# A change to a kernel

A Trainium2 kernel in raw Bass. Each change is traced through the code before it is run; then its result is given, and at the end why.

## The inputs

From the reference program:

~~~python
D_MODEL = 2048
BATCH = 1
SEQ = 256
DEPTH = 1
CHUNK = 64
D_MIX = D_MODEL
D_LRU = D_MIX // 2
D_POOL = D_MIX - D_LRU
LRU_HEADS = 16
LRU_HEAD_DIM = D_LRU // LRU_HEADS
CONV_WIDTH = 4
LRU_C = 8.0
POOL_WINDOWS = (2, 4, 8, 16)
POOL_GROUPS = len(POOL_WINDOWS)
POOL_GROUP_DIM = D_POOL // POOL_GROUPS
D_FF = ((8 * D_MODEL + 3 * 256 - 1) // (3 * 256)) * 256
N_MOD = 6
EPS = 1e-6
N_HEADS_MLA = 8
Q_LORA_RANK = 512
KV_LORA_RANK = 512
QK_NOPE_DIM = 128
QK_ROPE_DIM = 64
QK_HEAD_DIM = QK_NOPE_DIM + QK_ROPE_DIM
V_HEAD_DIM = 128
MLA_WIDTH = N_HEADS_MLA * V_HEAD_DIM
N_HEADS_SB = 8
SB_HEAD_DIM = 128
SB_WIDTH = N_HEADS_SB * SB_HEAD_DIM
D_FF_2 = -(-8 * D_MODEL // (3 * 256)) * 256
D_IN = Q_LORA_RANK + KV_LORA_RANK + QK_ROPE_DIM + 3 * SB_WIDTH + 2 * D_MODEL
Q_BLOCK = 128
ROPE_THETA = 10000.0
_drawn_inputs = setup_inputs
def setup_inputs(seed=0):
    out = dict(first_inputs(seed))
    for name, value in second_inputs(seed + 1).items():
        if name != "x":
            out[name + "_2"] = value
    return out
def setup_inputs(seed=0):
    import zlib
    import numpy as np
    out = dict(_drawn_inputs(seed))
    spreads = {}
    factors = {'g_norm_mix': 3.612,
     'b_conv': 4.468,
     'b_rg_a': 8.0,
     'b_rg_i': 8.0,
     'ls_pool': 2.705,
     'g_norm_ffn': 3.661,
     'g_norm1_2': 7.178,
     'g_norm2_2': 4.204,
     'g_q_latent_2': 8.0,
     'g_kv_latent_2': 8.0,
     'g_q_head_2': 8.0,
     'g_k_head_2': 8.0}
    for name, (base, spread) in spreads.items():
        noise = np.random.default_rng([zlib.crc32(name.encode()), seed]).standard_normal(out[name].shape)
        drawn = base * np.exp(spread * noise) if base else spread * noise
        out[name] = __import__('jax').numpy.asarray(drawn.astype(out[name].dtype))
    for name, factor in factors.items():
        out[name] = (out[name] * factor).astype(out[name].dtype)
    return out
~~~

## The kernel

This version passes the check below. Parts that the changes do not touch are left out, as marked.

~~~python
import numpy as np
from contextlib import ExitStack
import concourse.bass as bass
from concourse import mybir
F32 = mybir.dt.float32
F32R = mybir.dt.float32r
I32 = mybir.dt.int32
ALU = mybir.AluOpType
ACT = mybir.ActivationFunctionType
AX_X = mybir.AxisListType.X
T = 256
D = 2048
P = 128
KT = D // P
D_FF = 5632
LRU = 1024
HEADS = 8
EPS = 1e-6
COLS = 512
# ... lines 20 to 25 left out
COL = {}
# ... lines 27 to 38 left out
LAT = [("A", 8), ("B", 12), ("C", 16), ("A", 0), ("B", 4), ("A", 20), ("B", 24)]
# ... lines 40 to 42 left out
MERGED = (2, 3, 0, 1)
Q_WIN1, Q_LAT, Q_PROJ_B, Q_PROJ_A, Q_WOUT2 = 0, 4, 6, 8, 10
NATIVE = ((0, 24), (2 * U_WOUT1, 2 * U_FFN1))
def native_before(s):
    return sum(max(0, min(s, last) - first) for first, last in NATIVE)
ADA_OUT, ADA_2 = 4 * 16 + 40, 10 * 16
def ada_slot(at):
    if at < 4 * 16:
        return at % 8
    if at < ADA_OUT or at >= ADA_2:
        return at % 4
# ... lines 54 to 60 stand in the diff
          (3, 2), (3, 3), (3, 0), (3, 1)]
W_OUT1_PAIR = "BACB"
PIECES = [(0, 0), (1, 0), (0, 1), (1, 1), (2, 0), (2, 1), (3, 0), (3, 1)]
DOWN_LAST = [(0, 0), (0, 1), (1, 0), (1, 1), (0, 2), (1, 2), (0, 3), (1, 3)]
RING3 = ((2 * U_FFN1, 2 * U_WIN2 + 30), (2 * U_WOUT2 + 8, 2 * N_UNITS))
def ring(s):
    if s < 26:
        return s % 2, s
    for first, last in RING3:
        if first <= s < last:
# ... lines 71 to 76 left out
        self.at, self.start, self.per, self.turn = 0, 0, 0, None
# ... lines 78 to 81 left out
        self.at, self.per = self.start + self.per * turns, 0
    def value(self, more=0, times=1, over=1):
        n = (self.at + more) // over * times
        if not self.per:
            return n
        assert self.per % over == 0
        return self.turn * (self.per // over * times) + n
# ... lines 89 to 91 left out
        self.A, self.B, self.C = Count(), Count(), Count()
        self.ada, self.ada_group = Count(), Count()
        self.gate, self.hid = Count(), Count()
        self.quad, self.chain = Count(), Count()
# ... lines 96 to 110 left out
def build(nc, x, c_rows, positions, rows_src, weights, ada_w, base_const, att_const, rg_a, rg_i, w_pool, out):
    w_in, w_out, w_gate, w_up, w_down, w_in2, w_uq, w_ukv, w_pa, w_pb, w_out2, w_ffin2, w_ffout2 = weights
    with ExitStack() as ctx:
# ... lines 114 to 130 left out
        X = place("X", [P, 2, D])
# ... lines 132 to 144 left out
        PRM = place("PRM", [P, BLOCKS * P])
        MOD = place("MOD", [P, 192])
        BASE = place("BASE", [P, N_BASE])
        CA = place("CA", [P, 32])
        MC = place("MC", [P, 16])
        SM = place("SM", [P, 64])
# ... lines 151 to 154 left out
        yt = yf.rearrange("p (a b) -> p a b", a=2)
        ident, ones = BASE[:, IDENT:IDENT + P], BASE[:, ONES:ONES + P]
        tiles = lambda a, n: rf[:, a * T:(a + n) * T]
        ADA = [tiles(64 + 4 * i, 4) for i in range(4)] + [tiles(n, 4) for n in (4, 8, 12, 40)]
# ... lines 159 to 177 left out
        XT = [quad_of(16 + 4 * q) for q in range(4)]
        XP = [tiles(16 + 4 * n, 4).rearrange("p (a b) -> p a b", a=2) for n in range(2)]
        x_hat_of = lambda k: tiles(0, 16).rearrange("p (a b) -> p a b", a=2) if k == 1 else yt
# ... lines 181 to 191 left out
        RS1, TOTAL = SM[:, 48:50], SM[:, 56:58]
# ... lines 193 to 199 left out
        gf_row = next(src for block_at, r, n, c0, c1, src in rows_src if (block_at * P + r, n) == (gf_at, KT))\
            .rearrange("(o r) n -> o (r n)", o=1)
        sem = lambda n: ctx.enter_context(nc.semaphore(n))
        raw_in = [sem(f"raw_in{i}") for i in range(4)]
# ... lines 204 to 213 stand in the diff
            sem(n) for n in ("mix_w", "base_in", "c_in", "con_in", "pos_in", "rows_in", "x_rows"))
        c_t, prm_t, prm_ready, praw_zero, cact = (
            sem(n) for n in ("c_t", "prm_t", "prm_ready", "praw_zero", "cact"))
        sq_ready, ms_ready, rt_ready = (sem(n) for n in ("sq_ready", "ms_ready", "rt_ready"))
        x_step, x_gained, gf_in = sem("x_step"), sem("x_gained"), sem("gf_in")
        row_mm, row_ev, row_out, gt_row = sem("row_mm"), sem("row_ev"), sem("row_out"), sem("gt_row")
        gate_done, up_done, hid_t, hid_hi, hid_lo = (
            sem(n) for n in ("gate_done", "up_done", "hid_t", "hid_hi", "hid_lo"))
        conv_step, lam_done, c8_done, rg_mm, rg_sig, a_done, tanh_done, gelu_done, m2_done, root_done = (
            sem(n) for n in ("conv_step", "lam_done", "c8_done", "rg_mm", "rg_sig", "a_done", "tanh_done",
                             "gelu_done", "m2_done", "root_done"))
        conv_first, ix_done = sem("conv_first"), sem("ix_done")
        bands, pooled_mm, pooled, pool_mm, pool_ev = (
            sem(n) for n in ("bands", "pooled_mm", "pooled", "pool_mm", "pool_ev"))
        lat_sq, lat_ss, lat_ms, lat_rt, lat_ev, ang_done, trig_done = (
            sem(n) for n in ("lat_sq", "lat_ss", "lat_ms", "lat_rt", "lat_ev", "ang_done", "trig_done"))
        z_mm, z_dve, z_act, sp_done, u_mm, w_dve, a_act, y_mm, y_ev = (
            sem(n) for n in ("z_mm", "z_dve", "z_act", "sp_done", "u_mm", "w_dve", "a_act", "y_mm", "y_ev"))
        hd_sq, hd_ss, hd_ms, hd_rt, rope_in, rope_swap, hd_scaled = (
            sem(n) for n in ("hd_sq", "hd_ss", "hd_ms", "hd_rt", "rope_in", "rope_swap", "hd_scaled"))
        s_mm, s_dve, p_act, p_dve, pt_mm, pt_ev, o_mm, o_ev = (
            sem(n) for n in ("s_mm", "s_dve", "p_act", "p_dve", "pt_mm", "pt_ev", "o_mm", "o_ev"))
        s_out = sem("s_out")
        tiny_set = sem("tiny_set")
        m_turned = sem("m_turned")
# ... lines 239 to 241 left out
        def _(sp):
            c = Counts()
            def slot_free():
                last = 2 * (c.unit.at - 4)
                if any(first <= last < end for first, end in NATIVE):
                    sp.wait_ge(pe_sub, last + 2)
                elif last >= 0:
                    sp.wait_ge(lo_done, c.unit.value(-3, times=2) - native_before(last))
                c.unit.at += 1
                return (c.unit.at - 1) % 4
            def load(w, k, col):
                slot = slot_free()
                sp.dma_start(RAW[slot][:, :, :], w[:, bass.ds(k, 4), bass.ds(col, COLS)]).then_inc(raw_in[slot], 16)
# ... lines 255 to 257 left out
            def row_to_dram(k):
                sp.wait_ge(row_ev, k + 1)
                sp.dma_start(row_dram[k:k + 1, :].rearrange("o (r n) -> (o r) n", n=P), ROW16[:, :]).then_inc(row_out, 16)
            def row_from_dram(k, freed, value):
                sp.wait_ge(freed, value)
                sp.wait_ge(row_out, 16 * (k + 1))
                sp.dma_start(GT_ROW, row_dram[k:k + 1, :].to_broadcast([P, D])).then_inc(gt_row, 16)
            def ffn(k, wg, gcol, wu, ucol, wd):
                def gate_up(i):
                    group(wg, gcol + i * COLS)
                    group(wu, ucol + i * COLS)
                def down(i):
                    for n in range(4):
                        load(wd, i * 4, n * COLS)
# ... lines 272 to 274 left out
                with sp.Fori(2, NF - 2) as i:
# ... lines 276 to 281 left out
                for n in range(4):
                    load(wd, (NF - 3) * 4, n * COLS)
                    if n == 0:
                        row_from_dram(k, x_step, 4 * k)
                gate_up(NF - 1)
                for f, n in DOWN_LAST:
                    load(wd, (NF - 2 + f) * 4, n * COLS)
# ... lines 289 to 300 stand in the diff
                load(w_out, 4 * q, g * COLS)
                if n == 7:
                    row_to_dram(0)
                if n == 9:
# ... lines 305 to 311 left out
            with sp.Fori(0, 2) as i:
# ... lines 313 to 316 left out
            slot = slot_free()
            dst = RAW[slot][:, :, :].rearrange("p a (b n) -> p (a b) n", n=P)
            for half in (0, 64):
                sp.dma_start(dst[:, :, half:half + 64], w_in2[:, :, 1024:1088]).then_inc(raw_in[slot], 16)
            row_to_dram(2)
            with sp.Fori(3, 7) as i:
# ... lines 323 to 326 left out
            def heads(w, per, at, n, first, count):
                slot = slot_free()
                for k in range(4):
                    sp.dma_start(RAW[slot][:, k, :].rearrange("p (h n) -> p h n", n=n),
                                 w[:, k, :].rearrange("p (h m) -> p h m", m=per)[:, first:first + count, at:at + n])\
                        .then_inc(raw_in[slot], 16)
# ... lines 333 to 353 left out
            for n in range(4):
                for tb in range(2):
                    if n < 3 or tb:
                        sp.wait_ge(x_step, 12 + n + 1)
                    else:
                        sp.wait_ge(x_half, 4)
                    sp.dma_start(out[tb * P:(tb + 1) * P, n * 512:(n + 1) * 512], X[:, tb, n * 512:(n + 1) * 512])\
                        .then_inc(s_out, 16)
            sp.wait_ge(s_out, 8 * 16)
        EXTRA = {U_KPE: 1, **{U_LAT + n: 3 for n in range(7)}}
        def landed(eng, c):
            n = c.unit.at
            extra = sum(v for u, v in EXTRA.items() if u % 4 == n % 4 and u <= n)
            eng.wait_ge(raw_in[n % 4], c.unit.value(0, times=16, over=4) + 16 * (1 + extra))
        @block.gpsimd
        def _(pool):
            c = Counts()
            def ada(layer, col):
                for k in range(KT):
                    if layer == 0:
                        slot = ada_slot(c.ada.at)
                        if slot >= 8 and ada_uses(c.ada.at) == 0:
                            pool.wait_ge(pe_sub, 2 * U_WOUT1)
                        else:
                            pool.wait_ge(ada_op, ada_last(c.ada.at) + 1)
                    else:
                        slot = c.ada.at % 4
                        pool.wait_ge(ada_op, c.ada.value(-3))
# ... lines 382 to 403 stand in the diff
                    pool.dma_start(dst[64 * half:64 * half + 64, :, 64 * half:64 * half + 64], w[half])\
                        .then_inc(mix_w, 16)
            pool.dma_start(tiles(56, 8).rearrange("p (g n) -> p g n", n=T), w_pool).then_inc(mix_w, 16)
            for b in (4, 5, 6, 7, 8, 9, 10, 11):
                ada(0, b * ADA_COLS)
            pool.wait_ge(x_step, 4)
            pool.dma_start(GF_ROW, gf_row.to_broadcast([P, D])).then_inc(gf_in, 16)
            with pool.Fori(0, 10) as i:
                c.enter(i, ada=KT)
                ada(1, i * ADA_COLS)
            c.leave(10)
            pool.wait_ge(ada_op, c.ada.value())
# ... lines 416 to 418 left out
            for g in (10, 11):
                ada(1, g * ADA_COLS)
        @block.scalar
        def _(act):
            c = Counts()
            def step(ins):
                c.chain.at += 1
                ins.then_inc(act_chain, 1)
                act.wait_ge(act_chain, c.chain.value())
            def hi(n=1):
                for _ in range(n):
                    half, slot = c.sub.at % 2, c.unit.at % 4
# ... lines 431 to 442 left out
            def split(waits, src=YF, first=0):
                for q, (s, v) in enumerate(waits, first):
                    act.wait_ge(s, v)
                    nc.scalar.activation(H[:, 4 * q:4 * q + 4, 0:T], src[:, 4 * q:4 * q + 4, :], ACT.Copy)\
                        .then_inc(h_hi, 1)
            def split_merged(n):
                act.wait_ge(m_turned, n + 1)
                nc.scalar.activation(H[:, 4 * MERGED[n]:4 * MERGED[n] + 4, 0:T], four("D"), ACT.Copy).then_inc(h_hi, 1)
# ... lines 451 to 468 left out
            def squares_last(k, tb):
# ... lines 470 to 472 left out
                ins = nc.scalar.activation(JUNK[tb], X[:, tb, 1536:2048], ACT.Square,
# ... lines 474 to 479 left out
            def rms(k, rs=RS1):
                act.wait_ge(ms_ready, k + 1)
                nc.scalar.activation(rs, rs, ACT.Sqrt).then_inc(rt_ready, 1)
            def root(k, tb):
                act.wait_ge(ms_ready, 2 * k + tb)
                nc.scalar.activation(RS[:, 2 * tb:2 * tb + 2], MS[:, 2 * tb:2 * tb + 2], ACT.Sqrt, scale=1.0 / D)\
                    .then_inc(rt_ready, 1)
            def root_table(k):
                nc.scalar.activation(SM[:, 60 + k:61 + k], ones[:, 0:1], ACT.Sqrt)
            def affine_first(q):
# ... lines 490 to 498 stand in the diff
                if n >= 4:
                    act.wait_ge(h_tb, 8 * (k - 1) + n - 4 + 1)
                for t in range(4):
                    ins = nc.scalar.activation(FT[n % 4][:, t, :], PAIR[pairs[q % 2]][:, tb, t * P:(t + 1) * P],
                                               ACT.Identity, scale=MC[:, 4 * q + t:4 * q + t + 1],
                                               bias=MOD[:, shift + 4 * q + t:shift + 4 * q + t + 1])
# ... lines 505 to 526 left out
            def gate_row(k):
# ... lines 528 to 530 left out
                nc.scalar.activation(ROW16[:, :], MISC[0:KT, 0:P], ACT.Copy).then_inc(row_ev, 1)
# ... lines 532 to 539 left out
            def ffn(k, skip, final=False):
                def gate():
# ... lines 542 to 544 left out
                    nc.scalar.activation(G, flat("A"), ACT.Silu).then_inc(gate_done, 1)
                    c.gate.at += 1
                def hidden(dst=HID):
                    act.wait_ge(hid_t, c.hid.value(1))
                    nc.scalar.activation(dst[:, :, 0:T], four("B"), ACT.Copy).then_inc(hid_hi, 1)
# ... lines 550 to 583 left out
            for block_at, r, n, c0, c1, src in rows_src:
                if block_at == BLOCKS - 1:
                    act.wait_ge(praw_zero, 1)
                act.dma_start(PRAW[r:r + n, block_at, c0:c1], src).then_inc(rows_in, 16)
# ... lines 588 to 593 stand in the diff
            act.wait_ge(xt_in, 4)
            soft = SM[:, 8:16]
            act.wait_ge(prm_ready, 1)
            step(nc.scalar.activation(soft, PRM[:, COL["lru_lambda"]:COL["lru_lambda"] + 8], ACT.Abs))
            step(nc.scalar.activation(soft, soft, ACT.Exp, scale=-1.0))
            nc.scalar.activation(soft, soft, ACT.Ln, bias=1.0).then_inc(lam_done, 1)
# ... lines 600 to 602 left out
            def conv_first_tap(t):
                nc.scalar.activation(R[:, 24 + t, :], R[:, t, :], ACT.Identity, scale=tap(3, t),
                                     bias=PRM[:, COL["b_conv"] + t:COL["b_conv"] + t + 1]).then_inc(conv_first, 1)
            def sigmoids(n):
                act.wait_ge(rg_mm, 4 * n + 4)
                name, kind = ("b_rg_a", "b_rg_i")[n // 2], n // 2
                for t in range(n % 2 * 4, n % 2 * 4 + 4):
                    nc.scalar.activation(R[:, 32 + 8 * kind + t, :], flat("C")[:, t % 4 * T:(t % 4 + 1) * T],
                                         ACT.Sigmoid, bias=PRM[:, COL[name] + t:COL[name] + t + 1]).then_inc(rg_sig, 1)
            def pooled_out(n):
                act.wait_ge(pooled_mm, n + 1)
                nc.scalar.activation(POOLED[n], four("C"), ACT.Copy).then_inc(pooled, 1)
            def pool_out(n):
                for t in range(4):
                    act.wait_ge(pool_mm, 4 * n + t // 2 * 2 + 2)
                    at = COL["ls_pool"] + 4 * n + t
                    nc.scalar.activation(YF[:, 8 + 4 * n + t, :], four("C")[:, t, :], ACT.Copy, scale=PRM[:, at:at + 1])\
# ... lines 620 to 622 left out
            nc.scalar.activation(tiles(0, 4), flat("A"), ACT.Copy).then_inc(free["A"], 1)
            hi(2)
            act.wait_ge(pe_sub, 22)
            nc.scalar.activation(tiles(4, 4), flat("B"), ACT.Copy).then_inc(free["B"], 1)
            act.wait_ge(pe_sub, 24)
            act.wait_ge(free["A"], 1)
# ... lines 629 to 631 left out
            for s in range(2, 24):
                hi()
                if s == 2:
                    nc.scalar.activation(tiles(16, 4), flat("C"), ACT.Copy).then_inc(free["C"], 1)
# ... lines 636 to 639 left out
                    copy_out("A", tiles(20, 4))
# ... lines 641 to 661 left out
            nc.scalar.activation(tiles(12, 4), flat("A"), ACT.Copy).then_inc(free["A"], 1)
            act.wait_ge(m2_done, 1)
            nc.scalar.activation(tiles(32, 8), tiles(48, 8), ACT.Sqrt, scale=-1.0).then_inc(root_done, 1)
            act.wait_ge(free["A"], 3)
# ... lines 666 to 689 left out
                    copy_out("A", tiles(24, 4))
# ... lines 691 to 697 left out
                    copy_out("A", tiles(0, 4))
            win_body(8)
            for s in range(16):
# ... lines 701 to 708 left out
                    copy_out("A", tiles(16, 4))
                if s == 8:
                    act.wait_ge(tiny_set, 1)
                    act.wait_ge(lat_ss, 2)
                    nc.scalar.activation(YF[:, 8:10, :], MISC.rearrange("p (a b) -> p a b", a=2), ACT.Ln, bias=TINY,
                                         scale=1.0 / 512).then_inc(lat_ms, 1)
                if s == 10:
                    act.wait_ge(lat_ms, 1)
                    nc.scalar.activation(YF[:, 8:10, :], YF[:, 8:10, :], ACT.Exp, scale=-0.5).then_inc(lat_rt, 1)
            hi(2)
            copy_out("B", tiles(20, 4))
            for hp in range(4):
                for s in range(16):
                    hi()
                    if s == 1 and hp == 0:
                        act.wait_ge(pe_sub, c.sub.value(-2))
                        nc.scalar.activation(KPE, PAIR["C"][:, 0, 0:T], ACT.Copy).then_inc(free["C"], 1)
# ... lines 726 to 732 left out
                    if s == 5:
                        nc.scalar.activation(tiles(81, 3), tiles(81, 3), ACT.Ln, bias=1.0).then_inc(z_act, 1)
                    if s == 7 and hp == 1:
                        act.wait_ge(lat_ev, 1)
                        nc.scalar.activation(HQ[:, :, 0:T], R[:, 0:4, :], ACT.Copy).then_inc(h_hi, 1)
                    if s == 9:
                        copy_out("A", tiles(8 * hp + 32, 4), ACT.Sigmoid)
# ... lines 740 to 758 left out
            def head_inverse(hp):
# ... lines 760 to 762 left out
                nc.scalar.activation(tiles(73, 4), flat("CCAA"[hp]), ACT.Ln, bias=TINY, scale=1.0 / 192).then_inc(hd_ms, 1)
                act.wait_ge(hd_ms, hp + 1)
                nc.scalar.activation(tiles(73, 4), tiles(73, 4), ACT.Exp, scale=-0.5).then_inc(hd_rt, 1)
            split([(lat_ev, 1)], src=R, first=1)
            for n in range(7):
# ... lines 768 to 774 left out
                if n == 3:
                    act.wait_ge(free["A"], A_LAT - 1)
# ... lines 777 to 782 left out
            act.wait_ge(free["A"], A_LAT)
# ... lines 784 to 790 left out
            for hp in range(4):
# ... lines 792 to 802 left out
                nc.scalar.activation(SC, PAIR["B"][:, :, 0:384], ACT.Copy).then_inc(pt_ev, 1)
# ... lines 804 to 807 left out
                nc.scalar.activation(yf[:, 2 * hp * T:(2 * hp + 2) * T], MISC, ACT.Copy).then_inc(o_ev, 1)
# ... lines 809 to 824 left out
        def _(dve):
            c = Counts()
            def step(ins):
                c.chain.at += 1
                ins.then_inc(dve_chain, 1)
                dve.wait_ge(dve_chain, c.chain.value())
            def lo(n=1):
                for _ in range(n):
                    half, slot = c.sub.at % 2, c.unit.at % 4
                    j, _ = ring(c.sub.at)
                    dve.wait_ge(hi_done, c.sub.value(1) - native_before(c.sub.at))
                    nc.vector.tensor_tensor(WLO[j][:, :, :], RAW[slot][:, 2 * half:2 * half + 2, :],
                                            WHI[j][:, :, :].bitcast(F32), ALU.subtract).then_inc(lo_done, 1)
                    c.sub.at += 1
                    c.unit.at += half
# ... lines 840 to 846 stand in the diff
                scalar = CA[:, 16 * layer + kt:16 * layer + kt + 1]
                if kt == 0:
                    if c.ada_group.at:
                        dve.wait_ge(ada_red, c.ada_group.value())
                    ins = nc.vector.tensor_scalar(acc, ADA[slot], scalar, None, ALU.mult)
                else:
                    dve.wait_ge(ada_op, c.ada.value())
                    ins = nc.vector.scalar_tensor_tensor(acc, ADA[slot], scalar, acc, ALU.mult, ALU.add)
                ins.then_inc(ada_op, 1)
                c.ada.at += 1
            def ada_beside(layer, s, subs):
                for kt in range(KT):
                    if ADA_AFTER[subs][kt] == s:
                        ada(kt, layer)
                if s == subs - 1:
                    ada_end()
            def ada_end():
                dve.wait_ge(ada_red, c.ada_group.value(1))
                if c.ada_group.at < 4:
                    q = c.ada_group.at
                    quad = lambda t: t[:, 0:32].rearrange("p (w n) -> p w n", w=2)[:, :, 4 * q:4 * q + 4]
                    nc.vector.tensor_tensor(quad(MOD), SMALL[:, 0:8].rearrange("p (w n) -> p w n", w=2), quad(PRM), ALU.add)\
# ... lines 869 to 872 left out
                if c.ada_group.at < 10:
                    nc.vector.tensor_tensor(MOD[:, bass.ds(at, 8)], SMALL[:, 0:8], PRM[:, bass.ds(at, 8)], ALU.add)\
                        .then_inc(ada_bias, 1)
                else:
                    step(nc.vector.tensor_reduce(SUM8, flat("D").rearrange("p (a b) -> p a b", a=8), AX_X, ALU.add))
                    nc.vector.tensor_tensor(MOD[:, bass.ds(at, 8)], SUM8, PRM[:, bass.ds(at, 8)], ALU.add)\
                        .then_inc(ada_bias, 1)
                c.ada_group.at += 1
            def split(n_quads=4, src=YF, first=0):
                for q in range(first, first + n_quads):
                    c.quad.at += 1
                    dve.wait_ge(h_hi, c.quad.value())
                    nc.vector.tensor_tensor(H[:, 4 * q:4 * q + 4, T:2 * T], src[:, 4 * q:4 * q + 4, :],
                                            H[:, 4 * q:4 * q + 4, 0:T].bitcast(F32), ALU.subtract).then_inc(h_quad, 1)
            def split_merged(n):
                c.quad.at += 1
                dve.wait_ge(h_hi, c.quad.value())
                quad = slice(4 * MERGED[n], 4 * MERGED[n] + 4)
                nc.vector.tensor_tensor(H[:, quad, T:2 * T], four("D"), H[:, quad, 0:T].bitcast(F32), ALU.subtract)\
                    .then_inc(h_quad, 1)
            def mean_squares(k, squares):
                dve.wait_ge(sq_ready, squares)
                step(nc.vector.tensor_reduce(RS1, SS[:, 0:8].rearrange("p (a b) -> p a b", a=2), AX_X, ALU.add))
                nc.vector.tensor_scalar(RS1, RS1, 1.0 / D, EPS, ALU.mult, ALU.add).then_inc(ms_ready, 1)
            def modulation(gain, scale, groups, more=None):
                dve.wait_ge(ada_bias, groups)
                ins = nc.vector.scalar_tensor_tensor(MC[:, :], MOD[:, scale:scale + 16], 1.0, PRM[:, gain:gain + 16],
                                                     ALU.add, ALU.mult)
                if more is not None:
                    step(ins)
                    ins = nc.vector.tensor_tensor(MC[:, :], MC[:, :], PRM[:, more:more + 16], ALU.mult)
# ... lines 904 to 918 stand in the diff
            def gated(src, k, n):
                dve.wait_ge(gt_row, 16 * (k + 1))
                return nc.vector.tensor_tensor(TMP, src, row(GT_ROW, n), ALU.mult)
            def add_gated(k, n):
                nc.vector.tensor_tensor(chunk(X, n), TMP, chunk(X, n), ALU.add).then_inc(x_step, 1)
                dve.wait_ge(x_step, 4 * k + n + 1)
            def last_half(pair, k, tb, freed, end):
# ... lines 926 to 936 left out
                ins = nc.vector.tensor_tensor(X[:, tb, 1536:2048], TMP[:, tb, :], X[:, tb, 1536:2048], ALU.add)
# ... lines 938 to 943 left out
                if k == 1:
                    dve.wait_ge(gf_in, 16)
                    dve.wait_ge(sq_ready, 9 + 4)
                    nc.vector.tensor_tensor(GAINED[1][:, tb, :], X[:, tb, 1536:2048], GF_ROW[:, 1536:2048], ALU.mult)\
# ... lines 948 to 962 left out
            def x_hat(k, n):
                q, tb = PIECES[n]
                nc.vector.tensor_scalar(x_hat_of(k)[:, tb, q * 512:(q + 1) * 512], X[:, tb, q * 512:(q + 1) * 512],
                                        RS[:, 2 * tb + 1:2 * tb + 2], None, ALU.mult).then_inc(xhat, 1)
            def h_piece(k, n):
                q, tb = PIECES[n]
                quad, cols = slice(4 * q, 4 * q + 4), slice(tb * P, (tb + 1) * P)
                dve.wait_ge(ft_in, 8 * (k - 1) + n + 1)
                step(nc.vector.tensor_copy(H[:, quad, cols], FT[n % 4]))
                nc.vector.tensor_tensor(H[:, quad, T + tb * P:T + (tb + 1) * P], FT[n % 4],
                                        H[:, quad, cols].bitcast(F32), ALU.subtract).then_inc(h_tb, 1)
# ... lines 974 to 1014 left out
            def ffn(k, a_free, c_free, skip, layers):
# ... lines 1016 to 1042 left out
                def last_gained(n):
# ... lines 1044 to 1046 left out
                    nc.vector.tensor_tensor(GAINED[n % 2], chunk(X, n), row(GF_ROW, n), ALU.mult).then_inc(x_gained, 1)
# ... lines 1048 to 1071 left out
                for s in range(16):
# ... lines 1073 to 1077 left out
                    if s == 2:
                        dve.wait_ge(free["A"], freed[0] - 1)
# ... lines 1080 to 1101 left out
            def modulation_quad(q):
# ... lines 1103 to 1106 left out
                nc.vector.scalar_tensor_tensor(MC[:, at], MOD[:, 16 + 4 * q:20 + 4 * q], 1.0, PRM[:, gain:gain + 4], ALU.add,
                                               ALU.mult).then_inc(mc_done, 1)
            def window_bands():
                dve.wait_ge(x_turned, 4)
                step(nc.vector.memset(yf[:, 0:5 * WIDE], 0.0))
                step(nc.vector.tensor_copy(BAND[0][:, 16:16 + P], ident))
                for g in range(4):
                    s = 1 << g
                    step(nc.vector.tensor_tensor(BAND[g + 1][:, 16:], BAND[g][:, 16:], BAND[g][:, 16 - s:WIDE - s], ALU.add))
                for g in range(4):
                    first = BASE[:, INV + 16 * g:INV + 16 * g + 16]
                    for out_, w in ((RIGHT[g], P), (LEFT[g], 144)):
                        step(nc.vector.scalar_tensor_tensor(out_, BAND[g + 1][:, 16:16 + w], 1.0 / (2 << g),
                                                            BAND[0][:, 16:16 + w], ALU.mult, ALU.subtract))
                    step(nc.vector.tensor_tensor(LEFT[g][:, 0:16], BAND[g + 1][:, 16:32], first, ALU.mult))
                    ins = nc.vector.tensor_tensor(LEFT[g][:, 0:16], LEFT[g][:, 0:16], ident[:, 0:16], ALU.subtract)
                    if g < 3:
                        step(ins)
                ins.then_inc(bands, 1)
            for g in range(4):
                for kt in range(KT):
                    ada(kt, 0, (ACC, G)[g % 2])
# ... lines 1129 to 1142 stand in the diff
                                                            0.0, SM[:, 8:16], ALU.min, ALU.subtract))
# ... lines 1144 to 1149 stand in the diff
                n, kt = next(rest)
                ada(kt, 0, (ACC, G)[n % 2])
                if n >= 5 and kt == (8, 12)[n == 9]:
                    ada_end()
# ... lines 1154 to 1193 left out
            def residual_of(n, last, freed):
                dve.wait_ge(pe_sub, 2 * U_WOUT1 + last + 1)
# ... lines 1196 to 1261 left out
            for hp in range(4):
                for s in range(16):
# ... lines 1264 to 1279 left out
                    if s == 8 and hp == 1:
                        c.quad.at += 1
                        dve.wait_ge(h_hi, c.quad.value())
# ... lines 1283 to 1294 left out
            col = lambda name: PRM[:, COL[name]:COL[name] + 1]
            def rope_gains(hp):
                dve.wait_ge(hd_sq, 1 + 3 * (hp + 1))
                if hp == 0:
                    nc.vector.tensor_scalar(KPE, KPE, col("k_rope"), None, ALU.mult).then_inc(rope_in, 1)
# ... lines 1300 to 1337 left out
                step(nc.vector.scalar_tensor_tensor(SC, PAIR["A"][:, :, 0:384], 192 ** -0.5, both(MLA_NEG), ALU.mult,
                                                    ALU.add))
# ... lines 1340 to 1409 left out
        def _(pe):
# ... lines 1411 to 1466 left out
            def group(pair, src=H, k0=0, units=4, kind="W", quads=None, ada_after=None, counted=True, then={},
                      order=range(4), turned=None, tail=False):
                begin = 0
                if turned is not None:
# ... lines 1471 to 1489 left out
                    then = {**then, 3: lambda: [turn(k, n, pairs) for n in (6, 7)]}
# ... lines 1491 to 1506 left out
            def ada_sum(acc=ACC):
                pe.wait_ge(ada_op, c.ada_group.value(1, times=KT))
# ... lines 1509 to 1514 left out
            def ada_turn():
                pe.wait_ge(ada_op, c.ada_group.value(1, times=KT))
# ... lines 1517 to 1521 left out
            def turn_first():
                pe.wait_ge(ada_bias, c.ada_group.value())
                for q in range(4):
                    pe.wait_ge(xhat, q + 1)
# ... lines 1526 to 1528 left out
                    for t in range(4):
                        for tb in range(2):
                            at = (4 * q + t) * P
                            ins = nc.tensor.transpose(o[:, t, tb * P:(tb + 1) * P], yt[:, tb, at:at + P], ident)
# ... lines 1533 to 1536 left out
            def turn(k, n, pairs):
                q, tb = PIECES[n]
                pe.wait_ge(xhat, 8 * k - 4 + n + 1)
# ... lines 1540 to 1546 left out
            def row_turn(k, gate, groups):
# ... lines 1548 to 1550 left out
                nc.tensor.transpose(MISC[0:KT, 0:P], MOD[:, gate:gate + KT], ident).then_inc(row_mm, 1)
            def w_out_groups(quads, order=range(4), first={}):
# ... lines 1553 to 1555 left out
                for g in range(4):
                    group("AB"[g % 2], kind="T", quads=quads if g == 0 else None,
                          then={s: lambda at=8 * g + s: after(at) for s in range(8)}, order=range(4) if g else order,
                          tail=g == 3)
            def raw_of(sub):
# ... lines 1561 to 1567 stand in the diff
                    if first and s == 0 and used.at:
# ... lines 1569 to 1574 stand in the diff
                                         src[:, t0, :], begin and t % 2 == 0, last and s + k == 2)
                        else:
                            for tb in range(2):
                                ins = mm(o[:, tb, :], src[:, t0, tb * P:(tb + 1) * P], w[:, k, :], begin,
                                         last and s + k == 2)
                    ins.then_inc(pe_sub, 1)
                    c.sub.at += 1
                    if s in then:
                        then[s]()
                used.at += last
            def native_by_tokens(pair, src):
                w = [raw_of(c.sub.at + s) for s in range(2)]
                for tb in range(2):
                    for t0 in range(4):
                        ins = mm(PAIR[pair][:, tb, :], src[:, t0, tb * P:(tb + 1) * P], w[t0 // 2][:, t0 % 2, :], False,
                                 t0 == 3)
                        if tb and t0 % 2:
# ... lines 1592 to 1596 left out
            def ffn(k, beside, gate_at):
# ... lines 1598 to 1611 left out
                def down(ada_after=None, then=lambda n: {}):
                    pe.wait_ge(hid_lo, c.hid.value(1))
                    pe.wait_ge(gate_done, c.gate.value())
                    for n in range(4):
                        group("AC"[n % 2], kind="T", src=HID, units=1, ada_after=ada_after if n == 2 else None,
                              then=then(n))
# ... lines 1618 to 1636 left out
                down(ada_after=0 if beside else None, then=lambda n: {1: row_read} if n == 1 else {})
# ... lines 1638 to 1654 left out
            nc.tensor.transpose(MISC[:, 0:32], CRAW, ident[0:32, 0:32]).then_inc(c_t, 1)
            pe.wait_ge(cact, 1)
            pe.wait_ge(rows_in, 16 * len(rows_src))
            pe.wait_ge(praw_zero, 1)
# ... lines 1659 to 1671 stand in the diff
                    pe.wait_ge(conv_step, 12 * (n + 1))
                if n == 0:
                    pe.wait_ge(pool_chain, 1)
# ... lines 1675 to 1678 left out
                for t in range(n % 2 * 4, n % 2 * 4 + 4):
                    mm(flat("C")[:, t % 4 * T:(t % 4 + 1) * T], tiles(48 + 4 * kind, 4)[:, t * P:(t + 1) * P],
                       R[:, 24 + t, :], True, True).then_inc(rg_mm, 1)
            def windows(n):
# ... lines 1683 to 1685 left out
                else:
                    pe.wait_ge(free["A"], 2)
# ... lines 1688 to 1729 left out
            for n in range(2):
                group("A", then={7: lambda: pe.wait_ge(row_ev, 3)} if n == 0 else {})
# ... lines 1732 to 1739 left out
            group("B", ada_after=5, then={4: lambda: pe.wait_ge(lat_ms, 1)})
# ... lines 1741 to 1804 left out
            pe.wait_ge(free["A"], A_LAT)
# ... lines 1806 to 1852 left out
            for n in range(4):
                group("AB"[n % 2], units=2, kind="T", quads=None if n else Q_PROJ_A,
                      then={2: lambda: merged_turn(n - 1)} if n else {})
# ... lines 1856 to 1859 left out
def kernel(**inputs):
# ... lines 1861 to 1870 left out
    weights = [ktiles(n) for n in ("w_in", "w_out", "w_ffn_gate", "w_ffn_up", "w_ffn_down", "w_in_2", "w_uq_2",
                                   "w_ukv_2", "w_proj_mla_2", "w_proj_sb_2", "w_out_2", "w_ffn_in_2",
                                   "w_ffn_out_2")]
    ada_w = [ktiles("w_ada"), ktiles("w_ada_2")]
# ... lines 1875 to 1901 left out
    row, col = i[:, None], i[None, :]
# ... lines 1903 to 1911 left out
    for at in (0, 2 * P):
# ... lines 1913 to 1921 left out
~~~

## The check

Each version is built for the chip and then run in the instruction-level simulator with its race detector on. The run must end, and the outputs must be finite and agree with the reference within bounds. A version can fail by a data race, a semaphore race, a deadlock, NaN or inf, wrong values, a read of memory that it has not written, or a refusal by the build. The simulator fills memory that was never written with NaN and refuses most reads of bytes that still belong to an earlier tile. The race detector takes semaphore waits and drains, with what follows from them, as order. Queue order serves between TensorE's matmuls and transposes, except in the row-tile case below; on another engine it does not order a compute instruction's write after an earlier compute instruction's read, whatever the distance. It also counts as data races, when nothing orders them, two engines on one PSUM bank and 32-partition quadrant, reads included; two matmuls from different row tiles of one tiling mode into one bank and quadrant; and two Pool instructions in which different Q7 cores both read or both write the same 16 partitions, the cores being counted from each operand's start partition. A wait on an engine's compute instruction covers its earlier compute instructions. Most reads of SBUF or PSUM bytes last written under another tensor's name are refused, padding included.

## Change 1, to the kernel above

~~~diff
--- before.py
+++ after.py
@@ -54,7 +54,7 @@
     m = (at - ADA_OUT) % 12
     return m if m < 4 else 4 + m
 def ada_uses(at):
-    return sum(ada_slot(n) == ada_slot(at) for n in range(at))
+    return sum(ada_slot(n) == ada_slot(at) for n in range(0 if at < 4 * KT else 4 * KT, at))
 def ada_last(at):
     return max(n for n in range(at) if ada_slot(n) == ada_slot(at))
 W_OUT1 = [(0, 2), (0, 3), (1, 2), (1, 3), (2, 2), (2, 3), (0, 0), (0, 1), (1, 0), (1, 1), (2, 0), (2, 1),
@@ -204,10 +204,12 @@
         hi_done, lo_done, pe_sub = sem("hi_done"), sem("lo_done"), sem("pe_sub")
         pe_tb = sem("pe_tb")
         free = {p: sem(f"free_{p}") for p in "ABC"}
+        quad_in = [sem(f"quad_in{i}") for i in range(8)]
         ada_in = [sem(f"ada_in{i}") for i in range(16)]
         ada_op, ada_red, ada_bias = sem("ada_op"), sem("ada_red"), sem("ada_bias")
         yf_quad, h_hi, h_quad = sem("yf_quad"), sem("h_hi"), sem("h_quad")
         xhat, x_turned, xt_in, mc_done = sem("xhat"), sem("x_turned"), sem("xt_in"), sem("mc_done")
+        x_tile, rs_done = sem("x_tile"), sem("rs_done")
         ft_in, h_tb, x_half = sem("ft_in"), sem("h_tb"), sem("x_half")
         act_chain, dve_chain, pool_chain = sem("act_chain"), sem("dve_chain"), sem("pool_chain")
         mix_w, base_in, c_in, con_in, pos_in, rows_in, x_rows = (
@@ -289,12 +291,27 @@
             sp.dma_start(BASE[:, :], base_const).then_inc(base_in, 16)
             for n, source in enumerate(c_rows):
                 sp.dma_start(CRAW[16 * n:16 * n + 16, :], source).then_inc(c_in, 16)
-            for tb in range(2):
-                sp.dma_start(X[:, tb, :], x[tb * P:(tb + 1) * P, :]).then_inc(x_rows, 16)
-            sp.wait_ge(ada_op, 4)
+            def ada_quad(q, between):
+                for k in range(KT):
+                    slot = c.ada.at % 8
+                    if c.ada.at >= 8:
+                        sp.wait_ge(ada_op, c.ada.at - 7)
+                    sp.dma_start(ADA[slot].rearrange("p (w n) -> p w n", w=2),
+                                 ada_w[0][:, k, :].rearrange("p (w n) -> p w n", w=6)[:, 0:2, q * 512:(q + 1) * 512])\
+                        .then_inc(quad_in[slot], 16)
+                    c.ada.at += 1
+                    if k in between:
+                        between[k]()
+            def x_load():
+                for tb in range(2):
+                    sp.dma_start(X[:, tb, :], x[tb * P:(tb + 1) * P, :]).then_inc(x_rows, 16)
+            of_quad = lambda q, n: load(w_in, 4 * q, (0, COLS, 2 * LRU)[n])
+            x_load()
             for q in range(4):
-                for col in (0, COLS, 2 * LRU):
-                    load(w_in, 4 * q, col)
+                ada_quad(q, {n: lambda n=n: of_quad(q - 1, n // 4) for n in (4, 8)} if q else {})
+                of_quad(q, 0)
+            for n in (1, 2):
+                of_quad(3, n)
             for col in (2 * LRU + COLS, LRU, LRU + COLS):
                 group(w_in, col)
             for n, (g, q) in enumerate(W_OUT1):
@@ -382,22 +399,13 @@
                     pool.dma_start(ADA[slot], ada_w[layer][:, k, bass.ds(col, ADA_COLS)])\
                         .then_inc(ada_in[slot], 16)
                     c.ada.at += 1
-            def ada_quad(q):
-                for k in range(KT):
-                    slot = c.ada.at % 8
-                    if c.ada.at >= 8:
-                        pool.wait_ge(ada_op, c.ada.value(-7))
-                    pool.dma_start(ADA[slot].rearrange("p (w n) -> p w n", w=2),
-                                   ada_w[0][:, k, :].rearrange("p (w n) -> p w n", w=6)[:, 0:2, q * 512:(q + 1) * 512])\
-                        .then_inc(ada_in[slot], 16)
-                    c.ada.at += 1
             def step(ins):
                 c.chain.at += 1
                 ins.then_inc(pool_chain, 1)
                 pool.wait_ge(pool_chain, c.chain.value())
-            for q in range(4):
-                ada_quad(q)
+            c.ada.at = 4 * KT
             step(pool.memset(tiles(48, 8), 0.0))
+            pool.wait_ge(ada_op, c.ada.at - 2)
             for n, w in enumerate((rg_a, rg_i)):
                 dst = tiles(48 + 4 * n, 4).rearrange("p (t j) -> p t j", j=P)
                 for half in range(2):
@@ -490,9 +498,8 @@
                 act.wait_ge(mc_done, q + 1)
                 for t in range(4):
                     at = 4 * q + t
-                    ins = nc.scalar.activation(XT[q][:, t, :], XT[q][:, t, :], ACT.Identity, scale=MC[:, at:at + 1],
-                                               bias=MOD[:, at:at + 1])
-                ins.then_inc(h_hi, 1)
+                    nc.scalar.activation(XT[q][:, t, :], XT[q][:, t, :], ACT.Identity, scale=MC[:, at:at + 1],
+                                         bias=MOD[:, at:at + 1]).then_inc(x_tile, 1)
             def affine(k, n, shift, pairs):
                 q, tb = PIECES[n]
                 act.wait_ge(x_turned, 8 * k - 4 + n + 1)
@@ -588,6 +595,12 @@
             for n in range(4):
                 squares(n, x_rows, 32)
             rms(0)
+            act.wait_ge(rs_done, 1)
+            for q in range(4):
+                for tb in range(2):
+                    ins = nc.scalar.activation(yt[:, tb, q * 512:(q + 1) * 512], X[:, tb, q * 512:(q + 1) * 512],
+                                               ACT.Copy, scale=RS1[:, tb:tb + 1])
+                ins.then_inc(xhat, 1)
             for q in range(4):
                 act.wait_ge(x_turned, q + 1)
                 nc.scalar.activation(XT[q], four("DC"[q % 2]), ACT.Copy).then_inc(xt_in, 1)
@@ -840,7 +853,7 @@
             def ada(kt, layer, acc=ACC):
                 if layer == 0:
                     slot = ada_slot(c.ada.at)
-                    dve.wait_ge(ada_in[slot], 16 * ada_uses(c.ada.at) + 16)
+                    dve.wait_ge((quad_in if c.ada.at < 4 * KT else ada_in)[slot], 16 * ada_uses(c.ada.at) + 16)
                 else:
                     slot = c.ada.at % 4
                     dve.wait_ge(ada_in[slot], c.ada.value(4 * ada_uses(ADA_2) + 4 - ADA_2, times=16, over=4))
@@ -904,15 +917,9 @@
                 ins.then_inc(mc_done, 1)
             def normed():
                 dve.wait_ge(rt_ready, 1)
-                step(nc.vector.reciprocal(RS1, RS1))
-                for q in range(4):
-                    for tb in range(2):
-                        ins = nc.vector.tensor_scalar(yt[:, tb, q * 512:(q + 1) * 512], X[:, tb, q * 512:(q + 1) * 512],
-                                                      RS1[:, tb:tb + 1], None, ALU.mult)
-                    ins.then_inc(xhat, 1)
+                nc.vector.reciprocal(RS1, RS1).then_inc(rs_done, 1)
             def split_affine(q):
-                c.quad.at += 1
-                dve.wait_ge(h_hi, c.quad.value())
+                dve.wait_ge(x_tile, 4 * q + 4)
                 step(nc.vector.tensor_copy(H[:, 4 * q:4 * q + 4, 0:T], XT[q]))
                 nc.vector.tensor_tensor(H[:, 4 * q:4 * q + 4, T:2 * T], XT[q],
                                         H[:, 4 * q:4 * q + 4, 0:T].bitcast(F32), ALU.subtract).then_inc(h_quad, 1)
@@ -1129,14 +1136,14 @@
                     if g == 0 and kt == 9:
                         dve.wait_ge(prm_t, 1)
                         nc.vector.tensor_copy(PRM[:, :], MISC[:, 0:BLOCKS * P]).then_inc(prm_ready, 1)
+                    if g == 0 and kt == 5:
                         mean_squares(0, 4)
+                    if g == 0 and kt == 6:
                         normed()
                     if g and kt == 2:
                         modulation_quad(g - 1)
                     if g and kt == 9:
                         split_affine(g - 1)
-                    if g == 1 and kt == 12:
-                        window_bands()
                     if g == 2 and kt == 12:
                         dve.wait_ge(lam_done, 1)
                         step(nc.vector.scalar_tensor_tensor(SM[:, 0:8], PRM[:, COL["lru_lambda"]:COL["lru_lambda"] + 8],
@@ -1144,6 +1151,7 @@
                         nc.vector.tensor_scalar(SM[:, 0:8], SM[:, 0:8], 8.0, None, ALU.mult).then_inc(c8_done, 1)
             modulation_quad(3)
             split_affine(3)
+            window_bands()
             c.unit.at, c.sub.at = 12, 24
             rest = iter(ADA_REST)
             def ada_rest():
@@ -1561,7 +1569,7 @@
                 unit = sub // 2
                 pe.wait_ge(raw_in[unit % 4], 16 * (unit // 4) + 16)
                 return RAW[unit % 4][:, sub % 2 * 2:sub % 2 * 2 + 2, :]
-            def native(pair, src, quad, first, last, kind, then={}):
+            def native(pair, src, quad, first, last, kind, then={}, tile=None):
                 used, o = c.all[pair], PAIR[pair]
                 for s in range(2):
                     w = raw_of(c.sub.at)
@@ -1569,6 +1577,8 @@
                         pe.wait_ge(free[pair], used.value())
                     for k in range(2):
                         t0, begin = 2 * s + k, first and s + k == 0
+                        if tile is not None:
+                            tile(t0)
                         if kind == "W":
                             for t in range(4):
                                 ins = mm(o[:, t // 2, (t % 2) * T:(t % 2 + 1) * T], w[:, k, t * P:(t + 1) * P],
@@ -1659,13 +1669,14 @@
             for n in range(BLOCKS):
                 ins = nc.tensor.transpose(MISC[:, n * P:(n + 1) * P], PRAW[:, n, :], ident)
             ins.then_inc(prm_t, 1)
+            pe.wait_ge(prm_ready, 1)
             turn_first()
             pe.wait_ge(xt_in, 4)
             for q in range(4):
                 ada_sum((ACC, G)[q % 2])
-                pe.wait_ge(h_hi, q + 1)
                 for pair, kind in (("A", "W"), ("B", "W"), ("C", "T")):
-                    native(pair, XT[q], q, q == 0, q == 3, kind)
+                    tile = (lambda n: pe.wait_ge(x_tile, 4 * q + n + 1)) if pair == "A" else None
+                    native(pair, XT[q], q, q == 0, q == 3, kind, tile=tile)
             def gates(n):
                 kind = n // 2
                 if n < 2:
~~~

### Trace

1. Hunks in order.
   - `ada_uses` counts from 0 below 64 and from 64 above.
   - New semaphores: `quad_in[8]`, `x_tile`, `rs_done`.
   - SP drops its wait on `ada_op` 4, loads X first, and issues the 64 ada quads between the w_in units.
   - Pool loses `ada_quad`, starts at 64, runs its memset of tiles 48-55 early, then waits `ada_op` 62.
   - `affine_first` signals `x_tile` per tile instead of `h_hi` per quad.
   - ACT now writes `yt` (`xhat`) after `rs_done`.
   - DVE `ada` picks `quad_in` or `ada_in`. `normed` is only a reciprocal, and `split_affine` waits `x_tile`.
   - `mean_squares` moves to kt 5, `normed` to kt 6, and `window_bands` after `split_affine(3)`.
   - `native` gains `tile`. PE waits `prm_ready` before `turn_first`.

2. Slot counts. For at<64 the slot is at%8, so `ada_uses` is at//8 and DVE waits `quad_in[slot]` for 16, 32, up to 128 at 56..63. SP increments the same semaphore once per use. At 64, slot 0, uses is 0, so the wait is `ada_in[0]` ≥ 16, and Pool's first `ada_in[0]` increment is that load. At 68 it is 32.

3. Layer 2 constant. `ADA_2` is 160. Slot 0 is used at 64..103 ten times and at 104..159 (m=0) five times, so uses is 15. At 160 the formula gives (160+60+4-160)//4*16 = 256, the sixteenth load. Slots 1 to 3 also have m<4 five times, so one formula serves all four. Slots 8 and up occur only from 104, so `ada_uses(...) == 0` in Pool chooses as before.

4. Reuse of a slot by two queues. SP at=8 waits `ada_op` ≥ 1, at=63 waits 56. DVE's op 0 itself follows `quad_in[0]` ≥ 16, so two DMAs on one semaphore are never in flight together. Pool's at=64 waits `ada_last(64)+1` = 57, already under its 62. Op 56 read slot 0 after SP's DMA landed, so the hand-over from SP to Pool is ordered.

5. Order of w_in units. With q=0: (0,0). With q=1: the lambdas run inside the same trip, giving (0,1) after k=4 and (0,2) after k=8, then (1,0). With q=3: (2,1), (2,2), (3,0), then (3,1), (3,2). This is the removed nesting's order, 12 units, matching PE's A, B, C per quad.

6. Can SP block the ada stream that PE needs?
   - Unit 4 sits after at=36 and waits `pe_sub` 2. That needs unit 0, `ada_sum(0)` (`ada_op` 16) and `x_tile` 1..4. `mc_done` 1 comes at g=1, kt=2, which needs loads up to 18. All are issued.
   - Unit 5, after at=40 (`ada_op` 33), waits 4 and uses unit 1. Unit 6 waits `pe_sub` 6, unit 2, q=0 throughout.
   - DVE's g=2, kt=2 wants `ada_red` 2, so PE must finish units 0-2. Unit 2 was issued after at=24 (wait 17).
   - Unit 7, after at=52, waits 8, which is unit 3 with `x_tile` 8 and `mc_done` 2 from about op 35. Unit 8 waits 10, unit 4.
   - Unit 9, after at=63, waits 12, unit 5. At g=3, kt=2 `ada_red` 3 needs units 3-5, all issued by at=40.
   - Units 10 and 11 wait 14 and 16, in q=2, whose `x_tile` 12 follows `mc_done` 3 at g=3. No cycle here.

7. Is there a cycle at start-up? DVE kt 5 waits `sq_ready` 4, from ACT after `x_rows` 32, and X is loaded first. ACT `rms(0)` waits `ms_ready` 1, DVE kt 6 waits `rt_ready` 1, ACT waits `rs_done`. PE's new wait on `prm_ready` comes after its own `prm_t` increment, and DVE sets it at kt 9. Loads 8 and 9 need only `ada_op` 1 and 2. ACT's own `prm_ready` wait is after the XT copies. PE's `turn_first` waits `ada_bias` at value 0. The chain has no back edge.

8. Does the new `prm_ready` wait have a purpose? Transposes of PRAW write MISC, DVE reads it, and `turn_first` writes PSUM "D" and "C". Before, `xhat` came from DVE after that read. Now it comes from ACT and says nothing of kt 9. If MISC shares banks with a pair, `pe.wait_ge(prm_ready, 1)` orders the read first. That replaces the lost order.

9. `yt` and RS1. ACT reads RS1 as a pointer scale after `rs_done`, which follows the reciprocal. The square root's write is ordered by `rt_ready`. A tensor scale with `ACT.Copy` on SBUF also occurs in `pool_out`, and ACTIVATE takes per-partition scales. If the squares' junk output overlapped `yt`, `rs_done` would follow DVE's wait on `sq_ready` 4, so even that is ordered. Each `xhat` increment is on the tb=1 instruction, and a wait on it covers tb=0. DVE's later memset of yf waits `x_turned` 4, after PE's reads of `yt`.

10. `x_tile` readers. PE for pair A waits 4q+t0+1 before each t0, with t0 = 2s+k running 0..3. B and C follow on the same queue, after all four. The lambda is called inside its own q. `split_affine(q)` waits 4q+4 before reading all of XT[q]. Tiles are disjoint, so PE reading tile 0 beside ACT writing tile 1 is no conflict.

11. `h_hi` loses four increments, PE's wait `h_hi` ≥ q+1 goes, and `c.quad` loses four steps. The printed DVE waits are all `c.quad.value()` from zero, so they stay matched. `h_quad` is still incremented by `split_affine`, so `Q_LAT` = 4 holds. No printed line waits `h_hi` with a constant; hidden lines are not judged.

12. `window_bands` moved. Its consumers go through `bands`, and PE's windows come after the native part. DVE's waits before the new place are `ada_red`, `x_tile`, `lam_done`; none needs `bands`. The yf bytes it writes have no printed writer between the old and new place, since `pool_out` needs `pool_mm`, after the bands. G was live at the old place (g=1 uses G).

13. The early memset of tiles 48-55. It formerly followed `ada_op` 57. Printed early tile users are ADA (64-79, 4-15, 40-43) and XT (16-31), all clear of 48-55. The places of PRAW, CRAW, JUNK, ACC and the first squares' output are left out, so an overlap there cannot be excluded. The DMAs after it wait `pool_chain` 1 through `step`, then `ada_op` 62, stronger than the former 57, which covers tiles 56-63.

14. SP quads are fp32 copies without cast, transpose or accumulate, so HWDGE is legal (the Trainium skill's DMA page ties only cast and accumulate to GpSimd). Two 2 KiB runs per partition give few descriptors. Ten more semaphores are modest.

15. Weighing. Every printed wait has a matching count, and no cycle or unordered access appears. The riskiest new access is the unguarded early memset of tiles 48-55, closed for printed buffers by the ADA and XT indices. Next is `turn_first` over MISC, closed by `pe.wait_ge(prm_ready, 1)`. The forecast is a pass, with the remaining risk in a hidden alias of tiles 48-55, which would show as a data race.

Verdict before the run: it passes the check (chance of passing: 82 in 100).

### Result

The version passed the check. It also gave the right result on a Trainium2 chip.

## Why change 1 passed

A near version failed with a data race:

~~~text
PsumBankConflict: PSUM bank conflict (core 0): DVE READ(PS3) and the earlier PE WRITE(PS3) both use PSUM bank 7, partitions 0-31, and nothing orders them: the earlier instruction is PE instruction #12 and engine DVE is only synchronized with PE instructions through #4.
Prior Instruction I-6635 :  PE Matmult out=[dt.float32@PS3_set+896:[[1024, 128], [1, 128]]] in=[dt.float32@BASE_69_set:[[320, 128], [1, 128]], dt.float32@YF_58_set+2432:[[4096, 128], [1, 128]]] start_tensor_calc=True stop_tensor_calc=True is_transpose=True tile_size=(128, 128) tile_position=(0, 0)  update:S[x_turned]++1
[cut]
~~~

From that version to this one:

~~~diff
--- before.py
+++ after.py
@@ -1670,4 +1670,5 @@
                 ins = nc.tensor.transpose(MISC[:, n * P:(n + 1) * P], PRAW[:, n, :], ident)
             ins.then_inc(prm_t, 1)
+            pe.wait_ge(prm_ready, 1)
             turn_first()
             pe.wait_ge(xt_in, 4)
~~~

The change moves the `xhat` increment from DVE to ACT. Earlier, `normed()` signalled `xhat` on DVE after the copy `nc.vector.tensor_copy(PRM[:, :], MISC[:, 0:BLOCKS * P])`. A PE wait on it therefore also covered that PSUM read. Now ACT's `xhat` follows `rs_done`, set at `kt == 6`, while the copy stands at `kt == 9`. `xhat` no longer says that `MISC` has been read.

The added `pe.wait_ge(prm_ready, 1)` before `turn_first()` restores this, because `prm_ready` is incremented by the copy itself. It makes no cycle: PE increments `prm_t` before waiting.

The near version lacks only that line. Its message names a PE transpose that writes `PS3_set+896` from `YF_58_set+2432` and increments `x_turned`. That fits quad 0, `t` = 3, `tb` = 1 of `turn_first`: 3*256+128 = 896 in the output and 2048+384 = 2432 in `yt`. The DVE instruction is not named; it is likely the `PRM` copy, with `MISC` inside `PS3`. The placement of `MISC` is not printed.

The deciding rule is in the check and the Trainium skill's PSUM page: two engines on one bank and quadrant need an order, reads included.

The trace in hindsight. The forecast was right. Step 8 decided it; its conditional "If MISC shares banks with a pair" is now likely true by the message.
Step 9, "`ACT.Copy` on SBUF also occurs in `pool_out`": that input is `four("C")`, PSUM.
Step 12, "DVE's waits before the new place are `ada_red`, `x_tile`, `lam_done`": `quad_in` and `ada_op` are waited there too.
Step 13, "formerly followed `ada_op` 57" and "former 57": the old last wait was `c.ada.value(-7)` at 63, so 56.
Step 13 also rested on unprinted placements, and "covers tiles 56-63" was a guess. Step 11 left hidden `h_hi` constants open. The pass settles these doubts for the simulator. Step 15 ranked the memset above the real risk.

To carry over. When a signal moves to another engine, list the earlier instructions of the old engine that waits on it also covered, PSUM reads above all, and check that each still has a wait before another engine reads or writes the bank again.
